# A change to a kernel

A Trainium2 kernel in Tile. Each change is traced through the code before it is run; then its result is given, and at the end why.

## The inputs

From the reference program:

~~~python
D_MODEL = 2048
BATCH = 1
SEQ = 256
DEPTH = 1
HEAD_DIM = 64
MIX_WIDTH = D_MODEL
SWA_WIDTH = 3 * MIX_WIDTH // 8
SWA_HEADS = SWA_WIDTH // HEAD_DIM
SWA_KV_HEADS = SWA_HEADS // 3
SWA_GROUP = SWA_HEADS // SWA_KV_HEADS
WINDOW = 128
SWA_BLOCK = 128
REL_BUCKETS = 32
REL_MAX_DIST = 128
GLA_WIDTH = 3 * MIX_WIDTH // 8
GLA_HEADS = 4
GLA_DV = GLA_WIDTH // GLA_HEADS
GLA_DK = GLA_DV // 2
GLA_LOWRANK = 16
GLA_CHUNK = 64
GATE_NORMALIZER = 16.0
GATE_LOG_MIN = -1.0
SB_WIDTH = MIX_WIDTH - SWA_WIDTH - GLA_WIDTH
SB_HEADS = SB_WIDTH // HEAD_DIM
SB_BLOCK = 128
D_FF = 4 * D_MODEL
RMS_EPS = 1e-6
NEG_INF = -1e30
PROJ_SIZES = (
    SWA_WIDTH, SWA_KV_HEADS * HEAD_DIM, SWA_KV_HEADS * HEAD_DIM,
    GLA_HEADS * GLA_DK, GLA_HEADS * GLA_DK, GLA_WIDTH, GLA_WIDTH, GLA_LOWRANK,
    SB_WIDTH, SB_WIDTH, SB_WIDTH,
)
PROJ_WIDTH = sum(PROJ_SIZES)
HEAD_DIM_2 = 128
N_Q_HEADS = 8
N_KV_HEADS = 2
GQA_GROUP = N_Q_HEADS // N_KV_HEADS
ATTN_WIDTH = N_Q_HEADS * HEAD_DIM_2
def setup_inputs(seed=0):
    out = dict(first_inputs(seed))
    for name, value in second_inputs(seed + 1).items():
        if name != "x":
            out[name + "_2"] = value
    return out
def setup_inputs(seed=0):
    import zlib
    import numpy as np
    out = dict(_drawn_inputs(seed))
    spreads = {}
    factors = {'swa_sinks': 4.109,
     'gla_gate_b': 4.218,
     'gla_norm': 3.739,
     'sb_out_norm': 2.838,
     'rel_bias_table_2': 8.0,
     'b_ada_2': 2.762,
     'pre_norm_g_2': 8.0,
     'post_norm_g_2': 8.0,
     'attn_sink_2': 8.0,
     'pool_scale_2': 8.0,
     'b_merge_2': 39.248,
     'swa_out_norm': 2.961}
    for name, (base, spread) in spreads.items():
        noise = np.random.default_rng([zlib.crc32(name.encode()), seed]).standard_normal(out[name].shape)
        drawn = base * np.exp(spread * noise) if base else spread * noise
        out[name] = __import__('jax').numpy.asarray(drawn.astype(out[name].dtype))
    for name, factor in factors.items():
        out[name] = (out[name] * factor).astype(out[name].dtype)
    return out
~~~

## The kernel

This version passes the check below. Parts that the changes do not touch are left out, as marked.

~~~python
import math
from contextlib import ExitStack
import concourse.bass as bass
# ... lines 4 to 9 stand in the diff
AF = mybir.ActivationFunctionType
ALU = mybir.AluOpType
AX = mybir.AxisListType
P = 128
T = 256
D = 2048
KT = D // P
FF = 8192
EPS = 1e-6
NEG = -1e30
DMA_AHEAD = 3
SPLIT_AHEAD = 5
NRAW = 3
# ... lines 23 to 31 stand in the diff
@with_exitstack
def kernel_body(
    ctx: ExitStack, tc: tile.TileContext,
# ... lines 35 to 40 left out
):
    nc = tc.nc
    te, act, ve, po, sy = nc.tensor, nc.scalar, nc.vector, nc.gpsimd, nc.sync
    cp = ctx.enter_context(tc.tile_pool(name="cst", bufs=1))
    rawp = ctx.enter_context(tc.tile_pool(name="raw", bufs=NRAW))
    spl = ctx.enter_context(tc.tile_pool(name="spl", bufs=NSPLIT))
    heap = ctx.enter_context(tc.tile_pool(name="heap", bufs=NHEAP))
# ... lines 48 to 52 left out
    def C(shape, name, dt=F32):
        return cp.tile(shape, dt, name=name, tag=name)
    def H(name, dt=F32):
        return heap.tile([P, 512], dt, name=name, tag="h")
    def S(name, n=8):
        return tiny.tile([P, 16], F32, name=name, tag="s")[:, 0:n]
    def MM(name):
        return psm.tile([P, 2, 512], F32, name=name, tag="mm")
    def PA(name):
        return psa.tile([P, 512], F32, name=name, tag="pa")
    def v2(ap, a=2):
        return ap.rearrange("p (a b) -> p a b", a=a)
# ... lines 65 to 83 stand in the diff
    for ap, n in rows:
        po.dma_start(gr[o:o + n, 0:128], ap.rearrange("(j p) -> j p", p=P))
        GOFF.append(o)
        o += n
    swa_g_off = o
    po.dma_start(
        gr[o:o + 6, 0:128].rearrange("i (s c) -> i s c", s=2),
# ... lines 91 to 131 stand in the diff
    po.memset(rel[32:33, 0:20], 1.0)
    po.dma_start(rel[0:32, 0:12], rel_bias)
# ... lines 134 to 149 stand in the diff
        po.dma_start(v2(b), bass.AP(tensor=base.tensor, offset=base.offset + h0 * w + joff,
                                    ap=[[1, P], [hstep * w, 2], [1, 256]]))
        return v2(b)[:, :, ::-1]
    def W(ap):
        return ap.rearrange("(k p) n -> p k n", p=P)
    def modeA(src, c0, acts, evac, kt=KT, seg=None, need=None, name="a", k_row0=0):
        st = {}
        out_chunks = []
        nck = kt // 8
        for ci in range(nck):
            def dma(raw, ci=ci):
                k0 = k_row0 + ci * 8
                r = raw[:, 0:2048].rearrange("p (k n) -> p k n", n=256)
                if seg is None:
                    sy.dma_start(r, src[:, k0:k0 + 8, c0:c0 + 256])
                else:
                    for s in range(2):
                        sy.dma_start(r[:, :, s * 128:(s + 1) * 128],
                                     src[:, k0:k0 + 8, c0 + s * seg:c0 + s * seg + 128])
            def mm(half, hi, lo, ci=ci):
                if ci == 0 and half == 0:
                    st["ps"] = MM(f"ps_{name}")
                ps = st["ps"]
                for n in range(2):
                    for kk in range(4):
                        k = ci * 8 + half * 4 + kk
                        a = acts(k)
                        s = slice(kk * 256 + n * 128, kk * 256 + n * 128 + 128)
# ... lines 178 to 221 stand in the diff
        return rec
    def step(rec):
        if rec[2]:
            return
        if rec[1] > 0:
            rec[1] -= 1
            return
        try:
            rec[1] = next(rec[0]) or 0
        except StopIteration:
            rec[2] = True
    def pump():
        for rec in list(gens):
            step(rec)
        gens[:] = [r for r in gens if not r[2]]
    def drain(rec):
# ... lines 238 to 257 stand in the diff
                if c.perm:
                    rv = r.rearrange("p (k s n c) -> p n k s c", s=2, n=2, c=64)
                    hv = hi.rearrange("p (k n s c) -> p n k s c", n=2, s=2, c=64)
                    lv = lo.rearrange("p (k n s c) -> p n k s c", n=2, s=2, c=64)
                    for n in range(2):
                        act.activation(hv[:, n], rv[:, n], AF.Copy)
                        ve.tensor_tensor(lv[:, n], rv[:, n], hv[:, n], op=ALU.subtract)
                else:
                    act.activation(hi[:, 0:c.hw], r, AF.Copy)
# ... lines 267 to 282 stand in the diff
            pt = PA(f"pt_{name}")
            ptv = pt.rearrange("p (k t c) -> p k t c", k=2, t=2)
            for kk in range(2):
                for t in range(2):
                    te.transpose(ptv[:, kk, t, :], src[:, t, (k + kk) * P:(k + kk + 1) * P], ident)
            for kk in range(2):
                s = pt[:, kk * 256:(kk + 1) * 256]
                g = gain[:, k + kk:k + kk + 1]
                d = dst[k + kk]
                act.activation(d[:, 0:256], s, AF.Copy, scale=g)
                ve.scalar_tensor_tensor(out=d[:, 256:512], in0=s, scalar=g, in1=d[:, 0:256].bitcast(F32),
                                        op0=ALU.mult, op1=ALU.subtract)
    x_transposes(xt, h1, g_mix, "h1", range(0, KT, 2))
# ... lines 296 to 319 stand in the diff
        ov = v2(o)
        act.activation(ov, ps[:, :, 256:512], AF.Copy)
        ve.tensor_tensor(ov, ps[:, :, 0:256], ov, op=ALU.add)
        if row is not None:
            ve.tensor_tensor(ov, ov, row.unsqueeze(1).to_broadcast([P, 2, 256]), op=ALU.mult)
        return o
    mix = [None] * KT
# ... lines 327 to 332 stand in the diff
            o = H(f"{name}{t}")
            act.activation(o[:, 0:ncols], ps[:, t, 0:ncols], AF.Copy, scale=r1[:, t:t + 1])
            dic[t if key is None else (t, key)] = o
    def cols_dma(src, c0, n):
        def f(r, ci):
            k0 = ci * r.shape[1]
            sy.dma_start(r, src[:, k0:k0 + r.shape[1], c0:c0 + n])
        return f
    def ones_row_norm(tiles, width, name):
        pss = PA(f"pss_{name}")
        for i, o in enumerate(tiles):
            sq = H(f"sq_{name}")
            act.activation(sq, o, AF.Square)
            for n in range(2):
# ... lines 347 to 353 stand in the diff
            for n in range(2):
                j = 2 * i + n
                m = H(f"mix{base + j}", F32R)
# ... lines 357 to 424 left out
        rr = ones_row_norm(outs, 512, "sb")
# ... lines 426 to 432 left out
        ve.scalar_tensor_tensor(out=view(nm), in0=view(nm), scalar=-1.0, in1=nsk, op0=ALU.mult, op1=ALU.min)
        ve.tensor_tensor(view(es), view(nm), sk, op=ALU.add)
# ... lines 435 to 437 left out
        ve.tensor_tensor(den, den, es, op=ALU.add)
# ... lines 439 to 444 left out
        for off, n in ((0, 128), (128, 256)):
# ... lines 446 to 498 left out
        rr = ones_row_norm(outs, 768, "swa")
        norm_to_mix(outs, swa_c, rr, 0, "swa")
    def gla_gen():
        QD, KI, OB = {}, {}, {}
        st = {}
# ... lines 504 to 527 left out
        while 1 not in BK:
# ... lines 529 to 548 left out
        ve.scalar_tensor_tensor(out=ei, in0=BQ[1][:, 0:384], scalar=dk, in1=ei, op0=ALU.mult, op1=ALU.mult)
# ... lines 550 to 578 left out
        while (1, 1) not in BV:
            yield 0
        stt = []
        for hp in range(2):
# ... lines 583 to 591 left out
        ssg = S("ssg", 8)
        for t in range(2):
            for hp in range(2):
# ... lines 595 to 603 left out
                act.activation(ob[:, 0:384], pob[:, 0:384], AF.Copy)
                for hh in range(2):
                    c = t * 4 + hp * 2 + hh
# ... lines 607 to 613 stand in the diff
                    c = t * 4 + hp * 2 + hh
                    s = OB[t, hp][:, hh * 192:(hh + 1) * 192]
                    ve.scalar_tensor_tensor(out=s, in0=s, scalar=ssg[:, c:c + 1], in1=glan,
                                            op0=ALU.mult, op1=ALU.mult)
            yield 0
        for hp in range(2):
            while (1, hp) not in BR:
                yield 0
# ... lines 622 to 634 stand in the diff
                    te.transpose(pt[:, t * P:(t + 1) * P], OB[t, hp][:, c * P:(c + 1) * P], ident)
                m = H(f"mixb{hp}{c}", F32R)
                split_cols(m, pt[:, 0:256])
                mix[10 + 3 * hp + c] = m
            yield 0
    def spawner(d, key, fn):
# ... lines 641 to 647 stand in the diff
            if after:
                after()
        return f
# ... lines 651 to 664 left out
    chunks += modeB(cols_dma(wi, 1024, 256), h1a, chain(put_av, spawner(recs, "swa", swa_gen)), ncols=256,
                    kts=(8, 8), name="av")
    def bq_dma(r, ci):
        k0 = ci * r.shape[1]
        sy.dma_start(r[:, :, 0:384], wi[:, k0:k0 + r.shape[1], 1280:1664])
        sy.dma_start(r[:, :, 384:400], wi[:, k0:k0 + r.shape[1], 3584:3600])
    chunks += modeB(bq_dma, h1a, chain(lambda ps: put_tok(BQ, ps, 400, "bq"), spawner(recs, "gla", gla_gen)),
                    ncols=400, name="bq")
    chunks += modeB(cols_dma(wi, 1664, 384), h1a, lambda ps: put_tok(BK, ps, 384, "bk"), ncols=384, name="bk")
    for hp in range(2):
        chunks += modeB(cols_dma(wi, 2048 + hp * 384, 384), h1a,
                        lambda ps, hp=hp: put_tok(BV, ps, 384, f"bv{hp}", hp), ncols=384, name="bv")
    for hp in range(2):
# ... lines 678 to 715 left out
    def wo_evac(n):
        def f(ps):
            for t in range(2):
                s = xt[:, t, n * 512:(n + 1) * 512]
                ve.tensor_tensor(s, s, ps[:, t, :], op=ALU.add)
            recs["res", n] = spawn(res_gen(n))
        return f
    for n in range(4):
# ... lines 724 to 730 stand in the diff
        ve.tensor_reduce(r2sq, v2(ss2), axis=AX.X, op=ALU.add)
        ve.tensor_scalar(r2sq, r2sq, 1.0 / D, EPS, op0=ALU.mult, op1=ALU.add)
        ve.reciprocal(r2sq, r2sq)
    w1, w2 = W(w_mlp_in[0]), W(w_mlp_out[0])
    NS = 8
    slices = [dict() for _ in range(NS)]
    def w1_evac(s, p):
        def f(ps):
            o = evac_sum(ps, "mlp")
            ve.scalar_tensor_tensor(out=o, in0=o, scalar=0.0, in1=o, op0=ALU.max, op1=ALU.mult)
            for n in range(2):
                m = H(f"sl{s}_{2 * p + n}", F32R)
                split_cols(m, o[:, n * 256:(n + 1) * 256])
                slices[s][2 * p + n] = m
        return f
# ... lines 746 to 775 stand in the diff
            k0 = s * 8 + ci * 4
            sy.dma_start(r, w2[:, k0:k0 + 4, n * 512:(n + 1) * 512])
        return f
# ... lines 779 to 785 left out
    big = ctx.enter_context(tc.tile_pool(name="big", bufs=1))
    gdr = dram.tile([1, D], F32, name="gdr", tag="gdr")
    shift_c = C([P, KT], "shift_c")
    G_c = C([P, KT], "G_c")
# ... lines 790 to 799 stand in the diff
                raw = rawp.tile([P, 2048], F32, name="rawa", tag="raw")
                sy.dma_start(raw, wa[:, k, third * D:(third + 1) * D])
                if k == 0:
                    ve.tensor_scalar(acc, raw, e[:, 0:1], None, op0=ALU.mult)
# ... lines 804 to 814 stand in the diff
                    c0 = n * 512
                    bg = H(f"bgate{n}")
                    po.dma_start(bg[0:1, :], b_ada_2[0:1, 2 * D + c0:2 * D + c0 + 512])
# ... lines 818 to 824 left out
            if third < 2:
                col = H("adac")
# ... lines 827 to 832 left out
                pt = PA("padat")
# ... lines 834 to 841 left out
    def w1_chunks(s):
        res = []
        for p in range(4):
            need = None
            if s == 0 and p == 0:
                need = {(0, 0): lambda: [drain(recs["res", n]) for n in range(2)],
                        (1, 0): lambda: [drain(recs["res", n]) for n in (2, 3)]}
            ev = w1_evac(s, p)
            if s == 0 and p == 0:
                ev = chain(ev, lambda: (mlp_scale(), spawner(recs, "ada", ada_gen)()))
            res += modeA(w1, s * 1024 + p * 256, h2a, ev, need=need, name="w1")
        return res
    def w2_chunks(s):
# ... lines 855 to 897 stand in the diff
            for n in range(4):
                s = xt[:, t, n * 512:(n + 1) * 512]
                act.activation(s, s, AF.Copy, scale=r3[:, t:t + 1])
                yield 1
    wi2 = W(w_in_2[0])
    h3a = lambda k: h3[k]
    Q, KV, SA, SP = {}, {}, {}, {}
    ya = {}
    yp = {}
# ... lines 907 to 917 stand in the diff
        sc = 128 ** -0.5
        def biases(a):
            return [bias_tile(bd2, 512, 2 * a, 1, 128 * q, f"b2_{a}{q}") for q in range(2)]
        nxt = biases(0)
        for a in range(4):
            bias = nxt
# ... lines 924 to 929 stand in the diff
                l = PA(f"al{a}{qb}")
                for hh in range(2):
# ... lines 932 to 942 left out
            for qb in range(2):
                pt = PA(f"apt{a}{qb}")
# ... lines 945 to 973 left out
    def pool_gen(g, ps):
        acc = big.tile([P, D], F32, name=f"pads{g}", tag="acc")
# ... lines 976 to 987 left out
        lo, hi = 1, 272
# ... lines 989 to 991 left out
        lo, hi = 1, 272
        for sft in (1, 2, 4)[:g]:
            b = pad(f"pb{g}{sft}")
            lo, hi = lo + sft, hi - sft
# ... lines 996 to 1000 left out
        ve.tensor_tensor(fv, cc, inv.unsqueeze(1).to_broadcast([P, 2, 256]), op=ALU.mult)
        ve.tensor_tensor(fv, fv, uc, op=ALU.subtract)
# ... lines 1003 to 1007 left out
    def u_evac(g):
        def f(ps):
            gen = pool_gen(g, ps)
# ... lines 1011 to 1046 stand in the diff
            for n in range(2):
                j = 2 * g + n
                f = o[:, n * 256:(n + 1) * 256]
                ve.scalar_tensor_tensor(out=f, in0=f, scalar=ps_c[:, j:j + 1], in1=SP[g][:, n * 256:(n + 1) * 256],
                                        op0=ALU.mult, op1=ALU.mult)
# ... lines 1052 to 1072 stand in the diff
        def f(ps):
            o = evac_sum(ps, f"br{br}")
            ve.tensor_tensor(o, o, gate[br], op=ALU.mult)
            if br == 0:
                gate["m"] = o
            else:
                m0 = gate["m"]
                ve.tensor_tensor(m0, m0, o, op=ALU.add)
                for n in range(2):
                    m = H(f"mg{2 * p + n}", F32R)
                    split_cols(m, m0[:, n * 256:(n + 1) * 256])
                    merged[2 * p + n] = m
        return f
# ... lines 1086 to 1124 stand in the diff
    'w_ada_2', 'b_ada_2', 'pre_norm_g_2', 'post_norm_g_2', 'w_in_2', 'attn_sink_2', 'w_pool_group_2',
    'pool_scale_2', 'w_branch_attn_2', 'w_branch_pool_2', 'w_merge_2', 'b_merge_2', 'w_out_2',
]
_OUTS = [((1, 256, 2048), 'float32')]
def _constants():
    import numpy as np
    f = np.float32
    i = np.arange(128)
# ... lines 1133 to 1139 stand in the diff
        (row > col).astype(f),
        le,
    ], axis=1)
    oh = np.zeros((33, 896), f)
# ... lines 1144 to 1149 left out
    oh[b[ok], np.arange(383)[ok]] = 1.0
    oh[32, :383][~ok] = NEG
    rel = 255 - np.arange(511)
# ... lines 1153 to 1163 left out
def kernel(**inputs):
# ... lines 1165 to 1172 left out
    for name in _INS + list(consts):
        a = _np.ascontiguousarray(consts[name] if name in consts else inputs[name])
        arrays[f"in_{name}_dram"] = a
        args.append(nc.dram_tensor(f"in_{name}_dram", a.shape, _mybir.dt.from_np(a.dtype), kind="ExternalInput").ap())
    for i, (shape, dtype) in enumerate(_OUTS):
        dt = _mybir.dt.from_np(_np.dtype(dtype))
        args.append(nc.dram_tensor(f"out_{i}_dram", shape, dt, kind="ExternalOutput").ap())
# ... lines 1180 to 1184 left out
~~~

## The check

Each version is built for the chip and then run in the instruction-level simulator with its race detector on. The run must end, and the outputs must be finite and agree with the reference within bounds. A version can fail by a data race, a semaphore race, a deadlock, NaN or inf, wrong values, a read of memory that it has not written, or a refusal by the build. The simulator fills memory that was never written with NaN and refuses most reads of bytes that still belong to an earlier tile. Tile gives a tile its slot at its first write; tiles of one tag take their slots in the order in which the code first writes them, while other ready work may be reordered; a deadlock over slots is found when the kernel is built.

## Change 1, to the kernel above

~~~diff
--- before.py
+++ after.py
@@ -4,6 +4,7 @@
 import concourse.tile as tile
 from concourse import mybir
 from concourse._compat import with_exitstack
+from concourse.masks import make_identity
 F32 = mybir.dt.float32
 F32R = mybir.dt.float32r
 U32 = mybir.dt.uint32
@@ -23,9 +24,9 @@
 NSPLIT = 6
 NHEAP = 53
 class Chunk:
-    def __init__(self, dma, hw, mm, perm=False, pre=None, post=None):
-        self.dma, self.hw, self.mm, self.perm = dma, hw, mm, perm
-        self.pre = pre or {}
+    def __init__(self, dma, hw, mm, perm=False, nh=2, post=None):
+        self.dma, self.hw, self.mm, self.perm, self.nh = dma, hw, mm, perm, nh
+        self.pre = {}
         self.post = post
         self.raw = None
         self.parts = {}
@@ -65,19 +66,44 @@
     def split_cols(dst, src, w=256):
         act.activation(dst[:, 0:w], src, AF.Copy)
         ve.tensor_tensor(dst[:, w:2 * w], src, dst[:, 0:w], op=ALU.subtract)
-    def rsqrt(dst, src, scale, eps_t, n, post=-0.5):
-        act.activation(dst, src, AF.Ln, scale=scale, bias=eps_t[0:n])
-        act.activation(dst, dst, AF.Exp, scale=post)
+    def rsqrt(dst, src, scale, tmp):
+        v, t = tmp
+        if scale is None:
+            v = src
+        else:
+            ve.tensor_scalar(v, src, scale, EPS, op0=ALU.mult, op1=ALU.add)
+        act.activation(dst, v, AF.Ln)
+        act.activation(dst, dst, AF.Exp, scale=-0.5)
+        ve.tensor_tensor(t, v, dst, op=ALU.mult)
+        ve.tensor_tensor(t, t, dst, op=ALU.mult)
+        ve.tensor_scalar(t, t, -0.5, 1.5, op0=ALU.mult, op1=ALU.add)
+        ve.tensor_tensor(dst, dst, t, op=ALU.mult)
+    def new_raw():
+        return rawp.tile([P, 2048], F32, name="raw", tag="raw")
+    wi = w_in[0].rearrange("(k p) n -> p k n", p=P)
     xt = C([P, 2, D], "xt")
-    for c in range(2):
+    raw0 = new_raw()
+    grm = H("grm")
+    act.dma_start(grm[0:16, 0:128], norm_mix[0].rearrange("(j p) -> j p", p=P))
+    for c in range(4):
         for t in range(2):
-            sy.dma_start(xt[:, t, c * 1024:(c + 1) * 1024], x[0, t * P:(t + 1) * P, c * 1024:(c + 1) * 1024])
+            sy.dma_start(xt[:, t, c * 512:(c + 1) * 512], x[0, t * P:(t + 1) * P, c * 512:(c + 1) * 512])
+        if c < 2:
+            sy.dma_start(raw0[:, c * 1024:(c + 1) * 1024].rearrange("p (k n) -> p k n", n=256),
+                         wi[:, c * 4:c * 4 + 4, 3600:3856])
+    ident = C([P, P], "ident")
+    make_identity(nc, ident)
+    ones = C([P, P], "ones")
+    po.memset(ones, 1.0)
+    gcol = C([P, 128], "gcol")
+    g_mix = gcol[:, 112:128]
+    pg = PA("pgm")
+    te.transpose(pg[:, 0:16], grm[0:16, 0:128], ident[0:16, 0:16])
+    ve.tensor_copy(g_mix, pg[:, 0:16])
     csq = H("csq")
     csq2 = H("csq2")
-    ident = C([P, P], "ident")
-    po.dma_start(ident, cst_sq[:, 0:128])
     gr = H("gr")
-    rows = [(norm_mix[0], 16), (norm_mlp[0], 16), (pre_norm_g_2[0], 16), (b_merge_2[0], 32),
+    rows = [(norm_mlp[0], 16), (pre_norm_g_2[0], 16), (b_merge_2[0], 32),
             (sb_out_norm[0], 4), (pool_scale_2[0], 8), (c_2[0], 16)]
     GOFF = []
     o = 0
@@ -91,41 +117,24 @@
         swa_out_norm[0].rearrange("(s i c) -> i s c", s=2, c=64))
     o += 6
     ngr = o
-    po.dma_start(csq, cst_sq[:, 128:640])
-    po.dma_start(csq2[:, 0:128], cst_sq[:, 640:768])
-    ones = C([P, P], "ones")
-    po.memset(ones, 1.0)
-    eps_t = C([P, 1], "eps")
-    po.memset(eps_t, EPS)
-    tri = v2(H("tri", F32R), 4)
-    ones_r = H("ones_r", F32R)[:, 0:P]
-    ve.tensor_copy(ones_r, ones)
+    po.dma_start(csq, cst_sq[:, 0:512])
+    po.dma_start(csq2[:, 0:128], cst_sq[:, 512:640])
     M_MID, M_CUM, M_REV, M_STRICT = 0, 1, 2, 3
-    ve.tensor_copy(tri.rearrange("p a b -> p (a b)"), csq)
     cmask = csq2[:, 0:128]
-    gcol = C([P, 128], "gcol")
-    pg = PA("pg")
-    te.transpose(pg[:, 0:ngr], gr[0:ngr, 0:128], ident[0:ngr, 0:ngr])
-    ve.tensor_copy(gcol[:, 0:ngr], pg[:, 0:ngr])
-    g_mix, g_mlp, g_pre, bm_c, sb_c, ps_c, c_c = [
-        gcol[:, off:off + n] for off, (_, n) in zip(GOFF, rows)]
+    g_mlp, g_pre, bm_c, sb_c, ps_c, c_c = [gcol[:, off:off + n] for off, (_, n) in zip(GOFF, rows)]
     swa_c = gcol[:, swa_g_off:swa_g_off + 6]
     sink1 = C([P, 12], "sink1")
     po.dma_start(sink1, swa_sinks[0:1, :].broadcast_to([P, 12]))
     sink2 = C([P, 8], "sink2")
     po.dma_start(sink2, attn_sink_2[0:1, :].broadcast_to([P, 8]))
-    nsink1 = C([P, 12], "nsink1")
-    ve.tensor_scalar(nsink1, sink1, -1.0, None, op0=ALU.mult)
-    nsink2 = C([P, 8], "nsink2")
-    ve.tensor_scalar(nsink2, sink2, -1.0, None, op0=ALU.mult)
     gwt = H("gwt")
     glan = H("glan")[:, 0:192]
     po.dma_start(glan, gla_norm[0:1, :].broadcast_to([P, 192]))
     gw = gwt[0:17, 0:384]
     po.dma_start(gw[0:16, :], gla_gate_w[0])
     po.dma_start(gw[16:17, :], gla_gate_b[0:1, :])
-    oh = heap.tile([P, 512], F32, name="oh1", tag="h")
-    oh2 = heap.tile([P, 512], F32, name="oh2", tag="h")
+    oh = H("oh1")
+    oh2 = H("oh2")
     po.dma_start(oh[0:33, 0:384], cst_oh[:, 0:384])
     po.dma_start(oh2[0:33, :], cst_oh[:, 384:896])
     rel = H("rel")
@@ -134,16 +143,28 @@
     po.dma_start(rel[0:32, 12:20], rel_bias_table_2)
     bd1 = dram.tile([12, 384], F32, name="bd1", tag="bd1")
     bd2 = dram.tile([8, 512], F32, name="bd2", tag="bd2")
-    pb = PA("pb1")
-    te.matmul(pb[0:12, 0:384], rel[0:33, 0:12], oh[0:33, 0:384], start=True, stop=True)
-    rb = H("rb1")
-    ve.tensor_copy(rb[0:12, 0:384], pb[0:12, 0:384])
-    po.dma_start(bd1, rb[0:12, 0:384])
-    pb = PA("pb2")
-    te.matmul(pb[0:8, :], rel[0:33, 12:20], oh2[0:33, :], start=True, stop=True)
-    rb = H("rb2")
-    ve.tensor_copy(rb[0:8, :], pb[0:8, :])
-    po.dma_start(bd2, rb[0:8, :])
+    tri = v2(H("tri", F32R), 4)
+    ones_r = C([P, P], "ones_r", F32R)
+    nsink1 = C([P, 12], "nsink1")
+    nsink2 = C([P, 8], "nsink2")
+    def setup_gen():
+        yield 1
+        pg = PA("pg")
+        te.transpose(pg[:, 0:ngr], gr[0:ngr, 0:128], ident[0:ngr, 0:ngr])
+        ve.tensor_copy(gcol[:, 0:ngr], pg[:, 0:ngr])
+        ve.tensor_copy(tri.rearrange("p a b -> p (a b)"), csq)
+        ve.tensor_copy(ones_r, ones)
+        yield 0
+        ve.tensor_scalar(nsink1, sink1, -1.0, None, op0=ALU.mult)
+        ve.tensor_scalar(nsink2, sink2, -1.0, None, op0=ALU.mult)
+        yield 0
+        for nh, c0, w, o_, bd in ((12, 0, 384, oh, bd1), (8, 12, 512, oh2, bd2)):
+            pb = PA("pb")
+            te.matmul(pb[0:nh, 0:w], rel[0:33, c0:c0 + nh], o_[0:33, 0:w], start=True, stop=True)
+            rb = H("rb")
+            ve.tensor_copy(rb[0:nh, 0:w], pb[0:nh, 0:w])
+            po.dma_start(bd, rb[0:nh, 0:w])
+            yield 0
     def bias_tile(src, w, h0, hstep, joff, name):
         b = H(name)
         base = src[:, :]
@@ -178,44 +199,52 @@
                         te.matmul(ps[:, n, :], hi[:, s], a, start=(k == 0), stop=False)
                         te.matmul(ps[:, n, 0:256], lo[:, s], a[:, 0:256], start=False, stop=(k == kt - 1))
             out_chunks.append(Chunk(dma, 1024, mm, perm=seg is not None))
-        if need:
-            for (ci, half), fn in need.items():
-                out_chunks[ci].pre[half] = fn
+        set_need(out_chunks, need)
         out_chunks[-1].post = lambda: evac(st["ps"])
         return out_chunks
-    def modeB(dmas, acts, evac, ncols=512, kts=(4, 4, 4, 4), need=None, name="b"):
-        st = {}
+    def set_need(out_chunks, need):
+        for (ci, half), fn in (need or {}).items():
+            out_chunks[ci].pre[half] = fn
+    def modeB(dmas, acts, evac, ncols=512, kts=(4, 4, 4, 4), need=None, name="b", by_t=False):
+        st = {"parts": {}}
         out_chunks = []
-        k0 = 0
         ktot = sum(kts)
+        k0s = [sum(kts[:i]) for i in range(len(kts))]
+        def products(ci, half, hi, lo, t):
+            if "ps" not in st:
+                st["ps"] = MM(f"ps_{name}")
+            hk = kts[ci] // 2
+            o = st["ps"][:, t, 0:ncols]
+            for kk in range(hk):
+                k = k0s[ci] + half * hk + kk
+                a = acts(k)
+                s = slice(kk * ncols, (kk + 1) * ncols)
+                ah, al = a[:, t * P:(t + 1) * P], a[:, 256 + t * P:256 + (t + 1) * P]
+                te.matmul(o, ah, hi[:, s], start=(k == 0), stop=False)
+                te.matmul(o, ah, lo[:, s], start=False, stop=False)
+                te.matmul(o, al, hi[:, s], start=False, stop=(k == ktot - 1))
         for ci, kc in enumerate(kts):
-            hk = kc // 2
             def dma(raw, ci=ci, kc=kc):
                 dmas(raw[:, 0:kc * ncols].rearrange("p (k n) -> p k n", n=ncols), ci)
-            def mm(half, hi, lo, k0=k0, hk=hk):
-                if k0 == 0 and half == 0:
-                    st["ps"] = MM(f"ps_{name}")
-                ps = st["ps"]
-                for t in range(2):
-                    for kk in range(hk):
-                        k = k0 + half * hk + kk
-                        a = acts(k)
-                        s = slice(kk * ncols, (kk + 1) * ncols)
-                        ah, al = a[:, t * P:(t + 1) * P], a[:, 256 + t * P:256 + (t + 1) * P]
-                        o = ps[:, t, 0:ncols]
-                        te.matmul(o, ah, hi[:, s], start=(k == 0), stop=False)
-                        te.matmul(o, ah, lo[:, s], start=False, stop=False)
-                        te.matmul(o, al, hi[:, s], start=False, stop=(k == ktot - 1))
-            out_chunks.append(Chunk(dma, hk * ncols, mm))
-            k0 += kc
-        if need:
-            for (ci, half), fn in need.items():
-                out_chunks[ci].pre[half] = fn
-        out_chunks[-1].post = lambda: evac(st["ps"])
+            def mm(half, hi, lo, ci=ci):
+                products(ci, half, hi, lo, 0)
+                if by_t:
+                    st["parts"][2 * ci + half] = (hi, lo)
+                else:
+                    products(ci, half, hi, lo, 1)
+            out_chunks.append(Chunk(dma, kc // 2 * ncols, mm))
+        if by_t:
+            out_chunks[-1].post = lambda: evac(st["ps"], 0)
+            out_chunks.append(Chunk(None, 0, lambda h, *_: products(h // 2, h % 2, *st["parts"].pop(h), 1),
+                                    nh=2 * len(kts)))
+            out_chunks[-1].post = lambda: evac(st["ps"], 1)
+        else:
+            out_chunks[-1].post = lambda: evac(st["ps"])
+        set_need(out_chunks, need)
         return out_chunks
     chunks = []
     gens = []
-    extra = []
+    recs = {}
     def spawn(g):
         rec = [g, 0, False]
         gens.append(rec)
@@ -238,20 +267,25 @@
         while not rec[2]:
             rec[1] = 0
             step(rec)
-    def run(chunks):
-        nh = len(chunks) * 2
-        state = {"dma": 0, "split": 0}
+    def until(rec, cond):
+        while not cond():
+            rec[1] = 0
+            step(rec)
+    def run(chunks, loaded):
+        loads = [c for c in chunks if c.dma is not None]
+        pieces = [(c, h) for c in loads for h in range(c.nh)]
+        state = {"dma": loaded, "split": 0, "at": 0}
+        order = {id(c): i for i, c in enumerate(loads)}
         def do_dma(upto):
-            while state["dma"] < min(upto, len(chunks)):
-                c = chunks[state["dma"]]
-                c.raw = rawp.tile([P, 2048], F32, name="raw", tag="raw")
+            while state["dma"] < min(upto, len(loads)):
+                c = loads[state["dma"]]
+                c.raw = new_raw()
                 c.dma(c.raw)
                 state["dma"] += 1
         def do_split(upto):
-            while state["split"] < min(upto, nh):
-                i = state["split"]
-                do_dma(i // 2 + 1)
-                c, half = chunks[i // 2], i % 2
+            while state["split"] < min(upto, len(pieces)):
+                c, half = pieces[state["split"]]
+                do_dma(order[id(c)] + 1)
                 hi = spl.tile([P, 1024], F32R, name="hi", tag="hi")
                 lo = spl.tile([P, 1024], F32R, name="lo", tag="lo")
                 r = c.raw[:, half * c.hw:(half + 1) * c.hw]
@@ -267,16 +301,21 @@
                     ve.tensor_tensor(lo[:, 0:c.hw], r, hi[:, 0:c.hw], op=ALU.subtract)
                 c.parts[half] = (hi, lo)
                 state["split"] += 1
-        for i in range(nh):
-            do_dma(i // 2 + DMA_AHEAD)
-            do_split(i + SPLIT_AHEAD)
-            c, half = chunks[i // 2], i % 2
-            if half in c.pre:
-                c.pre[half]()
-            c.mm(half, *c.parts.pop(half))
-            if half == 1 and c.post:
-                c.post()
-            pump()
+        for c in chunks:
+            for half in range(c.nh):
+                if c.dma is not None:
+                    do_dma(order[id(c)] + DMA_AHEAD)
+                do_split(state["at"] + SPLIT_AHEAD)
+                if half in c.pre:
+                    c.pre[half]()
+                if c.dma is not None:
+                    c.mm(half, *c.parts.pop(half))
+                    state["at"] += 1
+                else:
+                    c.mm(half)
+                if half == c.nh - 1 and c.post:
+                    c.post()
+                pump()
     h1 = [H(f"h1_{k}", F32R) for k in range(KT)]
     def x_transposes(src, dst, gain, name, kks):
         for k in kks:
@@ -296,24 +335,26 @@
     def sumsq(dst, src, name):
         sc = H(f"sq_{name}")
         act.activation(sc[:, 0:src.shape[-1]], src, AF.Square, accum_out=dst)
-    def row_of(cols, dst, name):
+    def row_of(col, dst, name):
         pr = PA(f"pr_{name}")
+        dg = H(f"dg_{name}")
+        ve.tensor_scalar(dg[:, 0:128], ident, col, None, op0=ALU.mult)
+        te.matmul(pr[:, 0:P], ones, dg[:, 0:128], start=True, stop=True)
+        ve.tensor_copy(dst, pr[:, 0:P])
+    ss1 = C([P, 8], "ss1")
+    r1 = C([P, 2], "r1")
+    rrow = v2(H("rrow"))
+    def r1_gen():
         for t in range(2):
-            dg = H(f"dg_{name}")
-            ve.tensor_scalar(dg[:, 0:128], ident, cols[:, t:t + 1], None, op0=ALU.mult)
-            te.matmul(pr[:, t * P:(t + 1) * P], ones, dg[:, 0:128], start=True, stop=True)
-        ve.tensor_copy(dst, pr[:, 0:256])
-    ss1 = S("ss1", 8)
-    for t in range(2):
-        for n in range(4):
-            sumsq(ss1[:, t * 4 + n:t * 4 + n + 1], xt[:, t, n * 512:(n + 1) * 512], "x")
-    r1 = C([P, 2], "r1")
-    ve.tensor_reduce(r1, v2(ss1), axis=AX.X, op=ALU.add)
-    rsqrt(r1, r1, 1.0 / D, eps_t, P)
-    rrow = v2(H("rrow"))
-    row_of(r1, rrow[:, 0, :], "r1")
-    ve.tensor_scalar(rrow[:, 1, :], rrow[:, 0, :], 0.125, None, op0=ALU.mult)
-    wi = W(w_in[0])
+            for n in range(4):
+                sumsq(ss1[:, t * 4 + n:t * 4 + n + 1], xt[:, t, n * 512:(n + 1) * 512], "x")
+            yield 0
+        ve.tensor_reduce(r1, v2(ss1), axis=AX.X, op=ALU.add)
+        rsqrt(r1, r1, 1.0 / D, (S("v", 2), S("t", 2)))
+        yield 0
+        for t in range(2):
+            row_of(r1[:, t:t + 1], rrow[:, 0, t * P:(t + 1) * P], "r1")
+        ve.tensor_scalar(rrow[:, 1, :], rrow[:, 0, :], 0.125, None, op0=ALU.mult)
     h1a = lambda k: h1[k]
     def evac_sum(ps, name, row=None):
         o = H(name)
@@ -327,6 +368,8 @@
     CQ, CK, CV, AQ, AKV = {}, {}, {}, {}, {}
     BQ, BK, BV, BR = {}, {}, {}, {}
     def put(dic, key, ps, name, row):
+        if "r1" in recs:
+            drain(recs["r1"])
         dic[key] = evac_sum(ps, name, row)
     def put_tok(dic, ps, ncols, name, key=None):
         for t in range(2):
@@ -347,7 +390,8 @@
                 te.matmul(pss[:, 0:256], ones, sq[:, n * 256:(n + 1) * 256],
                           start=(i == 0 and n == 0), stop=(i == len(tiles) - 1 and n == 1))
         rr = H(f"rr_{name}")
-        rsqrt(rr[:, 0:256], pss[:, 0:256], 1.0 / width, eps_t, P)
+        t_ = H(f"rt_{name}")
+        rsqrt(rr[:, 0:256], pss[:, 0:256], 1.0 / width, (t_[:, 0:256], t_[:, 256:512]))
         return rr[:, 0:256]
     def norm_to_mix(tiles, gains, rr, base, name):
         for i, o in enumerate(tiles):
@@ -607,7 +651,7 @@
                     sumsq(ssg[:, c:c + 1], ob[:, hh * 192:(hh + 1) * 192], "g")
                 OB[t, hp] = ob
                 yield 0
-        rsqrt(ssg, ssg, 1.0 / 192, eps_t, P)
+        rsqrt(ssg, ssg, 1.0 / 192, (S("gv", 8), S("gt", 8)))
         for t in range(2):
             for hp in range(2):
                 for hh in range(2):
@@ -622,13 +666,10 @@
             for t in range(2):
                 br = BR[t, hp][:, 0:384]
                 e = H(f"sge{t}{hp}")[:, 0:384]
-                act.activation(e, br, AF.Exp, scale=-1.0)
-                ve.tensor_scalar(e, e, 1.0, None, op0=ALU.add)
-                ve.reciprocal(e, e)
-                ve.tensor_tensor(e, e, br, op=ALU.mult)
+                act.activation(e, br, AF.Silu)
                 o = OB[t, hp][:, 0:384]
                 ve.tensor_tensor(o, o, e, op=ALU.mult)
-            yield 0
+            yield 1 - hp
             for c in range(3):
                 pt = PA(f"pgt{hp}{c}")
                 for t in range(2):
@@ -641,7 +682,6 @@
         def f():
             d[key] = spawn(fn())
         return f
-    recs = {}
     def chain(evac, after=None):
         def f(ps):
             evac(ps)
@@ -724,7 +764,8 @@
         need = None
         if n == 0:
             need = {(0, 0): lambda: drain(recs["swa"]), (1, 1): lambda: drain(recs["sb"]),
-                    (2, 1): lambda: drain(recs["gla"])}
+                    (2, 1): lambda: until(recs["gla"], lambda: mix[11] is not None),
+                    (3, 0): lambda: drain(recs["gla"])}
         chunks += modeB(wo_dma(n * 512), lambda k: mix[k], wo_evac(n), need=need, name="wo")
     r2sq = C([P, 2], "r2sq")
     def mlp_scale():
@@ -746,30 +787,30 @@
     fin = {}
     ss3 = C([P, 2, 8], "ss3")
     yT = {}
-    def fin_gen(n):
+    def fin_gen(n, t):
         gf = fin["gf"][n]
-        for t in range(2):
-            s = xt[:, t, n * 512:(n + 1) * 512]
-            sumsq(ss3[:, 0, t * 4 + n:t * 4 + n + 1], s, "x3")
-            ve.tensor_tensor(s, s, gf, op=ALU.mult)
-            sumsq(ss3[:, 1, t * 4 + n:t * 4 + n + 1], s, "y3")
+        s = xt[:, t, n * 512:(n + 1) * 512]
+        sumsq(ss3[:, t, n:n + 1], s, "x3")
+        ve.tensor_tensor(s, s, gf, op=ALU.mult)
+        sumsq(ss3[:, t, 4 + n:5 + n], s, "y3")
+        if n < 3:
+            yield 0
+        pt = PA("pt_y")
+        for kk in range(4):
+            te.transpose(pt[:, kk * P:(kk + 1) * P], xt[:, t, (4 * n + kk) * P:(4 * n + kk + 1) * P], ident)
+        yT[n, t] = H(f"yT{n}{t}")
+        act.activation(yT[n, t], pt, AF.Copy)
         yield 0
-        for k in (4 * n, 4 * n + 2):
-            pt = PA("pt_y")
-            ptv = pt.rearrange("p (k t c) -> p k t c", k=2, t=2)
-            for kk in range(2):
-                for t in range(2):
-                    te.transpose(ptv[:, kk, t, :], xt[:, t, (k + kk) * P:(k + kk + 1) * P], ident)
-            yT[k] = H(f"yT{k}")
-            act.activation(yT[k], pt, AF.Copy)
     def w2_evac(s, n):
-        def f(ps):
-            for t in range(2):
+        def f(ps, ts=(0, 1)):
+            for t in ((ts,) if isinstance(ts, int) else ts):
                 d = xt[:, t, n * 512:(n + 1) * 512]
                 ve.scalar_tensor_tensor(out=d, in0=ps[:, t, :], scalar=r2sq[:, t:t + 1], in1=d,
                                         op0=ALU.mult, op1=ALU.add)
-            if s == NS - 1:
-                recs["fin", n] = spawn(fin_gen(n))
+                if s == NS - 1:
+                    recs["fin", n, t] = spawn(fin_gen(n, t))
+            if s == NS - 1 and n == 3:
+                recs["h3", ts] = spawn(h3_gen(ts))
         return f
     def w2_dma(s, n):
         def f(r, ci):
@@ -790,10 +831,7 @@
     gp = [None] * 4
     def ada_gen():
         e = C([P, KT], "silu_c")
-        act.activation(e, c_c, AF.Exp, scale=-1.0)
-        ve.tensor_scalar(e, e, 1.0, None, op0=ALU.add)
-        ve.reciprocal(e, e)
-        ve.tensor_tensor(e, e, c_c, op=ALU.mult)
+        act.activation(e, c_c, AF.Silu)
         for third in range(3):
             acc = big.tile([P, D], F32, name="acc", tag="acc")
             for k in range(KT):
@@ -804,11 +842,15 @@
                 else:
                     ve.scalar_tensor_tensor(out=acc, in0=raw, scalar=e[:, k:k + 1], in1=acc,
                                             op0=ALU.mult, op1=ALU.add)
-                yield 4
+                yield 3
             rowt = []
             for n in range(4):
                 pr = PA("pada")
-                te.matmul(pr, ones, acc[:, n * 512:(n + 1) * 512], start=True, stop=True)
+                ah, al = H(f"ah{n}", F32R), H(f"al{n}", F32R)
+                act.activation(ah, acc[:, n * 512:(n + 1) * 512], AF.Copy)
+                ve.tensor_tensor(al, acc[:, n * 512:(n + 1) * 512], ah, op=ALU.subtract)
+                te.matmul(pr, ones_r, ah, start=True, stop=False)
+                te.matmul(pr, ones_r, al, start=False, stop=True)
                 r = H(f"ada{n}")
                 act.activation(r[0:1, :], pr[0:1, :], AF.Copy)
                 if third == 2:
@@ -855,43 +897,43 @@
         res = []
         for n in range(4):
             need = {(0, 0): load_gf} if s == NS - 1 and n == 0 else None
-            res += modeB(w2_dma(s, n), lambda k, s=s: slices[s][k], w2_evac(s, n), kts=(4, 4), need=need, name="w2")
+            res += modeB(w2_dma(s, n), lambda k, s=s: slices[s][k], w2_evac(s, n), kts=(4, 4), need=need, name="w2",
+                         by_t=(s == NS - 1 and n == 3))
         return res
     chunks += w1_chunks(0)
     for s in range(1, NS):
         chunks += w1_chunks(s)
         chunks += w2_chunks(s - 1)
     chunks += w2_chunks(NS - 1)
-    h3 = [None] * KT
+    h3 = [H(f"h3_{k}", F32R) for k in range(KT)]
     r3 = C([P, 2], "r3")
-    def make_h3():
+    def h3_gen(t):
         for n in range(4):
-            drain(recs["fin", n])
+            drain(recs["fin", n, t])
         drain(recs["ada"])
-        sums = S("sums", 4)
-        ve.tensor_reduce(sums, ss3.rearrange("p a (t n) -> p (a t) n", t=2), axis=AX.X, op=ALU.add)
-        ve.tensor_scalar(sums, sums, 1.0 / D, None, op0=ALU.mult)
-        v1 = S("v1", 2)
-        ve.tensor_scalar(v1, sums[:, 0:2], EPS, None, op0=ALU.add)
-        u = S("u", 2)
+        sums, v1, u, v, w = S("sums", 2), S("v1", 1), S("u", 1), S("v", 1), S("w", 1)
+        ve.tensor_reduce(sums, ss3[:, t, :].rearrange("p (a n) -> p a n", a=2), axis=AX.X, op=ALU.add)
+        ve.tensor_scalar(v1, sums[:, 0:1], 1.0 / D, EPS, op0=ALU.mult, op1=ALU.add)
         ve.reciprocal(u, v1)
-        ve.tensor_tensor(u, u, sums[:, 2:4], op=ALU.mult)
+        ve.scalar_tensor_tensor(out=u, in0=u, scalar=1.0 / D, in1=sums[:, 1:2], op0=ALU.mult, op1=ALU.mult)
         ve.scalar_tensor_tensor(out=u, in0=u, scalar=EPS, in1=v1, op0=ALU.add, op1=ALU.mult)
-        act.activation(u, u, AF.Ln)
-        act.activation(u, u, AF.Exp, scale=-0.5)
-        act.activation(r3, v1, AF.Ln)
-        act.activation(r3, r3, AF.Exp, scale=-0.5)
-        rr = H("rr3")[:, 0:256]
-        row_of(u, rr, "r3")
+        r12 = S("r12", 1)
+        rsqrt(r12, u, None, (v, w))
+        rr = H("rr3")[:, 0:P]
+        row_of(r12, rr, "r3")
+        ts = slice(t * P, (t + 1) * P)
+        tl = slice(256 + t * P, 256 + (t + 1) * P)
         for k in range(KT):
-            h3[k] = H(f"h3_{k}", F32R)
-            f = yT[k - k % 2][:, (k % 2) * 256:(k % 2) * 256 + 256]
+            f = yT[k // 4, t][:, (k % 4) * P:(k % 4 + 1) * P]
             ve.scalar_tensor_tensor(out=f, in0=f, scalar=G_c[:, k:k + 1], in1=rr, op0=ALU.mult, op1=ALU.mult)
-            act.activation(h3[k][:, 0:256], f, AF.Identity, bias=shift_c[:, k:k + 1])
-            ve.scalar_tensor_tensor(out=h3[k][:, 256:512], in0=f, scalar=shift_c[:, k:k + 1],
-                                    in1=h3[k][:, 0:256].bitcast(F32), op0=ALU.add, op1=ALU.subtract)
-        yT.clear()
-        spawn(xn_gen())
+            act.activation(h3[k][:, ts], f, AF.Identity, bias=shift_c[:, k:k + 1])
+            ve.scalar_tensor_tensor(out=h3[k][:, tl], in0=f, scalar=shift_c[:, k:k + 1],
+                                    in1=h3[k][:, ts].bitcast(F32), op0=ALU.add, op1=ALU.subtract)
+        if t == 1:
+            yT.clear()
+            spawn(xn_gen())
+        yield 0
+        rsqrt(r3[:, t:t + 1], v1, None, (v, w))
     def xn_gen():
         yield 8
         for t in range(2):
@@ -907,11 +949,7 @@
     pool_act = {}
     def silu_put(dic, p, ps, name):
         o = evac_sum(ps, name)
-        e = H(f"{name}e")
-        act.activation(e, o, AF.Exp, scale=-1.0)
-        ve.tensor_scalar(e, e, 1.0, None, op0=ALU.add)
-        ve.reciprocal(e, e)
-        ve.tensor_tensor(o, o, e, op=ALU.mult)
+        act.activation(o, o, AF.Silu)
         dic[p] = o
     def att_gen():
         kk_, vv = v2(KV["k"]), KV["v"]
@@ -924,6 +962,8 @@
             if a < 3:
                 nxt = biases(a + 1)
             kv = a // 2
+            while a not in Q:
+                yield 0
             q_ = v2(Q[a])
             Ss, segs = [], []
             for qb in range(2):
@@ -1011,36 +1051,34 @@
             next(gen)
             recs["pool", g] = spawn(gen)
         return f
+    KV["v"] = {}
+    def put_v2(ps, t):
+        o = H(f"v2_{t}")
+        act.activation(o[:, 0:256], ps[:, t, 0:256], AF.Copy)
+        KV["v"][t] = o
+    chunks += modeB(cols_dma(wi2, 1280, 256), h3a, put_v2, ncols=256, kts=(8, 8), name="v2", by_t=True,
+                    need={(0, 0): lambda: drain(recs["h3", 0]), (2, 0): lambda: drain(recs["h3", 1])})
+    chunks += modeA(wi2, 1024, h3a, lambda ps: put(KV, "k", ps, "k2", None), name="k2")
     for p in range(4):
-        need = {(0, 0): make_h3} if p == 0 else None
-        chunks += modeA(wi2, p * 256, h3a, lambda ps, p=p: put(Q, p, ps, f"q{p}", None), need=need, name="q2")
-    chunks += modeA(wi2, 1024, h3a, lambda ps: put(KV, "k", ps, "k2", None), name="k2")
-    def put_v2(ps):
-        d = {}
-        for t in range(2):
-            o = H(f"v2_{t}")
-            act.activation(o[:, 0:256], ps[:, t, 0:256], AF.Copy)
-            d[t] = o
-        KV["v"] = d
-    chunks += modeB(cols_dma(wi2, 1280, 256), h3a, chain(put_v2, spawner(recs, "att", att_gen)), ncols=256,
-                    kts=(8, 8), name="v2")
-    for p in range(4):
-        chunks += modeA(wi2, 1536 + p * 256, h3a, lambda ps, p=p: silu_put(SA, p, ps, f"sa{p}"), name="ga")
+        ev = lambda ps, p=p: put(Q, p, ps, f"q{p}", None)
+        if p == 0:
+            ev = chain(ev, spawner(recs, "att", att_gen))
+        chunks += modeA(wi2, p * 256, h3a, ev, name="q2")
     for p in range(4):
         chunks += modeA(wi2, 2560 + p * 256, h3a, u_evac(p), name="u")
     for p in range(4):
-        chunks += modeA(wi2, 3584 + p * 256, h3a, lambda ps, p=p: silu_put(SP, p, ps, f"sp{p}"), name="gp")
+        chunks += modeA(wi2, 1536 + p * 256, h3a, lambda ps, p=p: silu_put(SA, p, ps, f"sa{p}"), name="ga")
     wpg = w_pool_group_2[0].rearrange("g (k p) d -> p (g k) d", p=P)
-    def pg_dma(raw):
-        sy.dma_start(raw.rearrange("p (k n) -> p k n", n=256), wpg)
-    def pg_mm(half, hi, lo):
-        for g in (2 * half, 2 * half + 1):
+    def pg_chunk(g):
+        def dma(raw):
+            sy.dma_start(raw[:, 0:512].rearrange("p (k n) -> p k n", n=256), wpg[:, 2 * g:2 * g + 2, :])
+        def mm(half, hi, lo):
             drain(recs["pool", g])
             ps = MM(f"ps_pg{g}")
             for n in range(2):
                 for kk in range(2):
                     a = pool_act[2 * g + kk]
-                    s = slice(((g % 2) * 2 + kk) * 256 + n * P, ((g % 2) * 2 + kk) * 256 + n * P + P)
+                    s = slice(kk * 256 + n * P, kk * 256 + n * P + P)
                     te.matmul(ps[:, n, :], hi[:, s], a, start=(kk == 0), stop=False)
                     te.matmul(ps[:, n, 0:256], lo[:, s], a[:, 0:256], start=False, stop=(kk == 1))
             o = evac_sum(ps, f"pgo{g}")
@@ -1052,21 +1090,21 @@
                 m = H(f"yp{j}", F32R)
                 split_cols(m, f)
                 yp[j] = m
-    chunks.append(Chunk(pg_dma, 1024, pg_mm))
+        return Chunk(dma, 512, mm, nh=1)
+    for p in range(4):
+        chunks += modeA(wi2, 3584 + p * 256, h3a, lambda ps, p=p: silu_put(SP, p, ps, f"sp{p}"), name="gp")
+        if p:
+            chunks.append(pg_chunk(p - 1))
     wm, wba, wbp = W(w_merge_2[0]), W(w_branch_attn_2[0]), W(w_branch_pool_2[0])
     merged = {}
     gate = {}
-    nbm = C([P, 32], "nbm")
-    ve.tensor_scalar(nbm, bm_c, -1.0, None, op0=ALU.mult)
     def gate_evac(p, br):
         def f(ps):
             o = evac_sum(ps, f"gt{br}")
             for n in range(2):
                 j = br * 16 + 2 * p + n
                 s = o[:, n * 256:(n + 1) * 256]
-                act.activation(s, s, AF.Exp, scale=-1.0, bias=nbm[:, j:j + 1])
-            ve.tensor_scalar(o, o, 1.0, None, op0=ALU.add)
-            ve.reciprocal(o, o)
+                act.activation(s, s, AF.Sigmoid, bias=bm_c[:, j:j + 1])
             gate[br] = o
         return f
     def br_evac(p, br):
@@ -1086,39 +1124,48 @@
     for p in range(8):
         c0 = p * 256
         chunks += modeA(wm, c0, h3a, gate_evac(p, 0), name="m0")
+        if p == 0:
+            chunks.append(pg_chunk(3))
         chunks += modeA(wm, D + c0, h3a, gate_evac(p, 1), name="m1")
         need = {(0, 0): lambda: drain(recs["att"])} if p == 0 else None
         chunks += modeA(wba, c0, lambda k: ya[k], br_evac(p, 0), kt=8, need=need, name="b0")
         chunks += modeA(wbp, c0, lambda k: yp[k], br_evac(p, 1), kt=8, name="b1")
     wo2 = W(w_out_2[0])
     og = {}
-    ss4 = C([P, 8], "ss4")
+    ss4 = C([P, 2, 5], "ss4")
+    spans = [(0, 512), (512, 512), (1024, 512), (1536, 256), (1792, 256)]
     def load_gp():
         for n in range(4):
             gp[n] = H(f"gp{n}")
             po.dma_start(gp[n], gdr[0:1, n * 512:(n + 1) * 512].broadcast_to([P, 512]))
-    def wo2_evac(n):
-        def f(ps):
-            for t in range(2):
-                o = H(f"og{n}{t}")
-                sumsq(ss4[:, t * 4 + n:t * 4 + n + 1], ps[:, t, :], "o")
-                ve.tensor_tensor(o, ps[:, t, :], gp[n], op=ALU.mult)
-                og[t, n] = o
+    def wo2_evac(i):
+        c0, w = spans[i]
+        def f(ps, ts=(0, 1)):
+            for t in ((ts,) if isinstance(ts, int) else ts):
+                o = H(f"og{i}{t}")
+                sumsq(ss4[:, t, i:i + 1], ps[:, t, 0:w], "o")
+                ve.tensor_tensor(o[:, 0:w], ps[:, t, 0:w], gp[c0 // 512][:, c0 % 512:c0 % 512 + w], op=ALU.mult)
+                og[t, i] = o
+            if i == 4:
+                finish(ts)
         return f
-    for n in range(4):
-        chunks += modeB(cols_dma(wo2, n * 512, 512), lambda k: merged[k], wo2_evac(n),
-                        need={(0, 0): load_gp} if n == 0 else None, name="wo2")
-    run(chunks)
-    r4 = S("r4", 2)
-    ve.tensor_reduce(r4, v2(ss4), axis=AX.X, op=ALU.add)
-    rsqrt(r4, r4, 1.0 / D, eps_t, P)
-    for t in range(2):
-        for n in range(4):
-            o = og[t, n]
-            c0 = n * 512
-            ve.scalar_tensor_tensor(out=o, in0=o, scalar=r4[:, t:t + 1], in1=xt[:, t, c0:c0 + 512],
-                                    op0=ALU.mult, op1=ALU.add)
-            sy.dma_start(out[0, t * P:(t + 1) * P, c0:c0 + 512], o)
+    def finish(t):
+        r4 = S("r4", 1)
+        ve.tensor_reduce(r4, ss4[:, t, :], axis=AX.X, op=ALU.add)
+        rsqrt(r4, r4, 1.0 / D, (S("v4", 1), S("t4", 1)))
+        for i, (c0, w) in enumerate(spans):
+            o = og[t, i][:, 0:w]
+            ve.scalar_tensor_tensor(out=o, in0=o, scalar=r4, in1=xt[:, t, c0:c0 + w], op0=ALU.mult, op1=ALU.add)
+            sy.dma_start(out[0, t * P:(t + 1) * P, c0:c0 + w], o)
+    for i, (c0, w) in enumerate(spans):
+        chunks += modeB(cols_dma(wo2, c0, w), lambda k: merged[k], wo2_evac(i), ncols=w,
+                        kts=(4, 4, 4, 4) if w == 512 else (8, 8), by_t=(i == 4),
+                        need={(0, 0): load_gp} if i == 0 else None, name="wo2")
+    x_transposes(xt, h1, g_mix, "h1", range(0, KT, 2))
+    recs["r1"] = spawn(r1_gen())
+    spawn(setup_gen())
+    chunks[0].raw = raw0
+    run(chunks, 1)
 _INS = [
     'x', 'norm_mix', 'w_in', 'swa_sinks', 'rel_bias', 'gla_gate_w', 'gla_gate_b', 'gla_norm', 'swa_out_norm',
     'sb_out_norm', 'w_out', 'norm_mlp', 'w_mlp_in', 'w_mlp_out', 'norm_final', 'c_2', 'rel_bias_table_2',
@@ -1133,7 +1180,6 @@
     row, col = i[:, None], i[None, :]
     le = (row <= col).astype(f)
     sq = np.concatenate([
-        np.eye(128, dtype=f),
         le - (row <= 63).astype(f),
         le,
         (row > col).astype(f),
~~~

### Trace

1. Hunks in order.
- Import: `make_identity`.
- `Chunk`: `nh` replaces the `pre` argument.
- Setup: new `rsqrt` with a Newton step; `raw0` (tag "raw") loaded early; `grm` (tag "h"); `ident` built on chip; `g_mix` moves to `gcol[:, 112:128]`; `cst_sq` columns shift by 128; `eps_t` goes; `ones_r` moves to the "cst" pool.
- `setup_gen` defers gains, `tri`, sinks and bias tables.
- `modeB` gains `by_t`: t=0 products, then a load-free chunk for t=1. `run` counts pieces.
- `r1_gen` defers statistics; `row_of` does one column.
- GLA: Silu, `until`.
- `fin_gen(n, t)`, `h3_gen(t)`: split by token half; `ss3` and `yT` re-indexed.
- `ada`: two F32R matmuls.
- Second layer: order v2, k2, q, u, ga, gp; pooled chunks split in four; Sigmoid gates.
- Output: five spans, `ss4 [P,2,5]`, `finish(t)`.
- `_constants`: the eye goes.

2. Constants. After the eye goes, five 128-wide matrices remain (mid, cum, two `row > col`, `le`), 640 columns. `cst_sq[:, 0:512]` and `[:, 512:640]` fit. `ngr` is 16+16+32+4+8+16+6 = 98, so `gcol[:, 0:98]` does not meet columns 112:128. `zip(GOFF, rows)` matches the six names.

3. Is `raw0` what chunk 0 wants? Widths sum to 3600 at the start of the third mixer's first block, and `raw0` receives columns 3600:3856 with k 0..3 in elements 0..1023 and k 4..7 in 1024..2047. That is the `p (k n)` layout of `modeA`'s load. `run(chunks, 1)` sets `state["dma"]` to 1, so load 0 is skipped and `c.raw` is set. The line that makes chunk 0 is left out.

4. Do deferred values exist before readers are emitted? The first pump steps `r1_gen`; `put` drains it before the first `evac_sum` with `rrow`. Of the later token evacuations, the printed `put_tok` follows the third mixer's projections; the body of `put_av` is left out. `setup_gen` has its pauses: pump 1 yields 1, pump 2 counts down, pump 3 writes `gcol` and `tri`, pump 4 the sinks, pumps 5 and 6 write `bd1` and `bd2`. A `modeA` projection of 16 k tiles has four pumps, and the printed spawns of `swa_gen` and `gla_gen` come after several. `tri`, `ones_r` and `bd1` are therefore written ahead in trace order. Where `sb` is spawned is left out.

5. `rsqrt`. With `dst` equal to `src` (r1, ssg), `v` is computed first, so the overwrite of `dst` is harmless. t = v*y*y, then 1.5 - 0.5t, then y*t: correct Newton. With `scale None`, `v = src`; `S("v", 1)` in `h3_gen` is then never written and never read. In `ones_row_norm`, `v` and `t` are the two halves of `t_`; only one PSUM input is read per VectorE instruction.

6. `by_t`, first use: w2 with s=7, n=3, kts (4,4). Load pieces W0..W3 run t=0 and keep their (hi, lo). The extra chunk has `nh=4`; h=0..3 gives (ci, half) = (0,0),(0,1),(1,0),(1,1), and `k0s` [0,4] with hk=2 gives k 0..7. `start` is at k=0 for each t, and t=0 and t=1 lie in different 2 KiB banks of `[P,2,512]`, so the second start does not clear the first's written-bits; the PSUM page's zero region is one bank. Evacuating t=0 while TensorE writes t=1 touches two banks.

7. Can the held pairs deadlock six slots? At the first t=1 trip, `do_split(at + 5)` asks for V0..V4 with W0..W3 held: V0 and V1 get slots, V2 waits for W0. W0's last reader is the t=1 product of h=0, which needs only `slices[7]` and W0. For v2, V6 waits for V0, whose t=1 product needs `h3`'s second half. That comes from `h3_gen(1)`, spawned in w2's t=1 evacuation and first stepped in the pump right after it. Its work needs heap, tiny and PSUM slots, not "hi" or "lo". No instruction in the chain waits on V6. In wo2's last span no later piece exists.

8. h3 in halves. t=0 writes columns 0:128 and 256:384, exactly `ah` and `al` of t=0; t=1 writes the others. Needs are (0,0) and (2,0); out_chunks index 2 is the load-free chunk because `set_need` runs after its append. `yT[n, t]` holds four 128-column blocks, read as `yT[k // 4, t]` at k % 4. `ss3[:, t, n]` and `[:, t, 4+n]` reduce to two sums; the u formula equals the old one. `xn_gen` is spawned at t=1 and starts with `yield 8`, so r3 column 1 is written in trace order first.

9. Does `ada` finish in time? 48 trips at four pumps is 192 plus tails, and the MLP has about 256 halves; `drain(recs["ada"])` covers the rest. `ones_r` and `ah`, `al` are all F32R, so the matmul types agree; the PSUM output is one bank.

10. Second layer. `att_gen` is spawned after q0 with k and v ready, and `while a not in Q: yield 0` covers later ones. `SA` now comes after u. The lines that read `SA` are left out; in the old order `att_gen` was also spawned before any `SA` projection. `pg_chunk(p-1)` follows gp p, so `SP[p-1]` exists; `pg_chunk(3)` follows m0, after gp 3, and before b1. Its slices kk*256+n*128 stay in 512, matching hw=512 and `wpg[:, 2g:2g+2]`. Late binding: `g`, `p` and `ev` are bound.

11. wo. Piece (2,1) covers k 10 and 11; `until` steps until `mix[11]` is set, and the c loop also sets 12 in the same step. (3,0) drains before 12..15.

12. Output. Span 3 reads `gp[3][:, 0:256]`, span 4 `gp[3][:, 256:512]`. kts (8,8) with 256 columns gives hw 1024. All five `ss4` columns for t are written before `finish(t)`. `ts` is an integer at i=4 only.

13. Space, per partition: xt 16384, raw 24576, split 49152, heap 108544, big 8192: 206848. Visible constants are about 2600, with a net growth of about 420 bytes. The usable SBUF is about 212,800, leaving some 3400 for "tiny" and unseen tiles at 64 bytes each. The depth of "tiny" is left out, so the total cannot be closed exactly, yet the growth is small.

14. Weighing. No printed line gives a wrong index, missing writer or cycle. Residual risks are the `SA` wait and the new activation functions, which the Trainium skill lists as ScalarE functions (Silu, Sigmoid). The riskiest access is the t=1 reading of `h3` and the held splits; `(2, 0): lambda: drain(recs["h3", 1])` closes it. The forecast is a pass.

Verdict before the run: it passes the check (chance of passing: 75 in 100).

### Result

The version passed the check.

## Why change 1 passed

A near version read memory that it had not written, or went out of bounds:

~~~text
RuntimeError: Attempt to read data for sbuf tensor rrow_229 (id: 44) accessed memory that's uninitialized
~~~

From that version to this one:

~~~diff
--- before.py
+++ after.py
@@ -245,5 +245,5 @@
     chunks = []
     gens = []
-    extra = []
+    recs = {}
     def spawn(g):
         rec = [g, 0, False]
@@ -369,4 +369,6 @@
     BQ, BK, BV, BR = {}, {}, {}, {}
     def put(dic, key, ps, name, row):
+        if "r1" in recs:
+            drain(recs["r1"])
         dic[key] = evac_sum(ps, name, row)
     def put_tok(dic, ps, ncols, name, key=None):
@@ -681,5 +683,4 @@
             d[key] = spawn(fn())
         return f
-    recs = {}
     def chain(evac, after=None):
         def f(ps):
@@ -1162,5 +1163,5 @@
                         need={(0, 0): load_gp} if i == 0 else None, name="wo2")
     x_transposes(xt, h1, g_mix, "h1", range(0, KT, 2))
-    spawn(r1_gen())
+    recs["r1"] = spawn(r1_gen())
     spawn(setup_gen())
     chunks[0].raw = raw0
~~~

The easiest break is `rrow`. The change moves the first norm's statistics out of straight-line setup into `r1_gen`, which is advanced one step per `pump()`. It yields after t=0, after t=1 and after `rsqrt`; only its fourth step calls `row_of` and fills `rrow`.

A `modeA` projection of 16 k tiles has two chunks, so four halves. In `run`, `c.post()` stands before `pump()`. At the first evacuation only three pumps have run, so `r1` exists but `rrow` does not.

The near version spawned `r1_gen` without a record, and `put` went straight to `evac_sum`. Its message names that tensor: "sbuf tensor rrow_229 ... accessed memory that's uninitialized". The reading instruction is not named; likely it is the multiply by `row` in `evac_sum`.

Here `recs["r1"] = spawn(r1_gen())` keeps the record, and `drain(recs["r1"])` in `put` steps the generator to its end before `evac_sum`, so the writes are traced first. The rule is the code's own trace order plus the check's failing of a read of memory that the version has not written. Tile orders a read behind a write only if that write was traced earlier. In the kernel before the change `row_of` ran inline ahead of `run(chunks)`, which protected the same read.

The trace in hindsight. Step 4 decided it: "`put` drains it before the first `evac_sum` with `rrow`". It did not count that, undrained, three pumps precede the evacuation and `rrow` needs four; the near run shows this.

Step 7 dates the request wrongly: "At the first t=1 trip, `do_split(at + 5)` asks for V0..V4". Already at the W3 trip the bound takes in V0..V3; the first t=1 trip adds only V4. Its slot chain, V2 on W0 and V6 on V0, recounts correctly.

The pass settles the doubts on space (step 13), held slots (step 7) and the wait on `SA` (step 10) for the checker; no run on the chip is shown. Steps 3, 4, 10 and 13 named left-out lines.

To carry over. When setup work moves into a generator stepped by `pump()`, count its steps against the halves before the first evacuation that reads its result, noting that `c.post()` runs before `pump()`, and look for a drain in front of that read.
